# A change to a kernel

A Trainium2 kernel in raw Bass. Each change is traced through the code before it is run; then its result is given, and at the end why.

## The inputs

From the reference program:

~~~python
D_MODEL = 1024
BATCH = 1
SEQ = 256
DEPTH = 2
N_A_LAYERS = DEPTH // 2
N_B_LAYERS = DEPTH - N_A_LAYERS
POOL_WINDOWS = (2, 4, 8, 16)
N_POOL_GROUPS = len(POOL_WINDOWS)
POOL_GROUP = D_MODEL // N_POOL_GROUPS
N_HEADS = 16
QK_NOPE_DIM = 128
QK_ROPE_DIM = 64
QK_DIM = QK_NOPE_DIM + QK_ROPE_DIM
V_DIM = 128
Q_LORA_RANK = 256
KV_LORA_RANK = 128
ROPE_THETA = 10000.0
Q_BLOCK = 128
D_FF = 2816
RMS_EPS = 1e-6
N_EVEN = (DEPTH + 1) // 2
N_ODD = DEPTH // 2
N_NORMS = 6
D_FF_2 = ((8 * D_MODEL // 3 + 127) // 128) * 128
FFN_RES = 0.5
SB_HEADS = 8
SB_HEAD_DIM = 64
SB_WIDTH = SB_HEADS * SB_HEAD_DIM
SB_BLOCK = 128
CONV_CH = D_MODEL // 2
CONV_WIDTH = 31
EVEN_IN = 3 * SB_WIDTH + 2 * CONV_CH
EVEN_OUT = SB_WIDTH + CONV_CH
GLA_HEADS = 4
GLA_KEY = D_MODEL // 2
GLA_VAL = D_MODEL
GLA_DK = GLA_KEY // GLA_HEADS
GLA_DV = GLA_VAL // GLA_HEADS
GATE_RANK = 16
GATE_TAU = 16.0
GLA_CHUNK = 64
ODD_IN = 2 * GLA_KEY + 2 * GLA_VAL + GATE_RANK
NORM_EPS = 1e-6
def setup_inputs(seed=0):
    out = dict(first_inputs(seed))
    for name, value in second_inputs(seed + 1).items():
        if name != "x":
            out[name + "_2"] = value
    return out
def setup_inputs(seed=0):
    import zlib
    import numpy as np
    out = dict(_drawn_inputs(seed))
    spreads = {}
    factors = {'ffn_pre_norm': 2.786,
     'ffn_post_norm': 3.488,
     'kv_in_norm': 7.073,
     'ckv_norm': 7.119,
     'q_lora_norm': 8.0,
     'conv_ln_b_2': 3.471,
     'gla_b_gate_2': 8.0}
    for name, (base, spread) in spreads.items():
        noise = np.random.default_rng([zlib.crc32(name.encode()), seed]).standard_normal(out[name].shape)
        drawn = base * np.exp(spread * noise) if base else spread * noise
        out[name] = __import__('jax').numpy.asarray(drawn.astype(out[name].dtype))
    for name, factor in factors.items():
        out[name] = (out[name] * factor).astype(out[name].dtype)
    return out
~~~

## The kernel

This version passes the check below. Parts that the changes do not touch are left out, as marked.

~~~python
import concourse.bass as bass
from concourse import mybir
from contextlib import ExitStack
P = 128
TOKENS, D, F = 256, 1024, 2816
TT = TOKENS // P
KD = D // P
NF = F // P
HEADS, ROPE, NOPE = 16, 64, 128
GROUP = 4
SB_PAIRS = 4
CONV_W, CONV_TILES = 31, 4
PE_TAPS = (0, 3, 3, 3)
# ... lines 14 to 23 left out
COL = {name: KD * i for i, name in enumerate(PRE_GAINS)}
# ... lines 25 to 30 left out
ROW_USERS = ("pool", "final", "ffn4", "hyb", "ffn5", "ffn6", "gla", "ffn7")
def stage_plan(stages):
    plan, at = [], dict(a=0, b=0, update=0, norm=0, square=0, xt=0, ffn=0, row=0, y=0, scaled=0, deferred=0, turned=0)
    for kind, i in stages:
        name = kind + str(i) if kind == "ffn" else kind
        second = kind in ("hyb", "gla") or (kind == "ffn" and i >= 4)
        reuse = bool(plan) and plan[-1]["kind"] == "kv"
        late = kind == "ffn" and not reuse
# ... lines 39 to 45 stand in the diff
        s["norm_post"] = s["norm_mid"] + mid
        s["square_mid"] = at["square"] + pre * (1 if late else 2)
        s["square_post"] = s["square_mid"] + (0 if kind == "kv" else mid)
        plan.append(s)
        at["a"] += A_TILES[kind]
        at["b"] += B_TILES.get(kind, 0)
        at["norm"] += pre + mid + (2 if second else 0)
        at["square"] = s["square_post"] + (4 if second else 0)
# ... lines 54 to 62 left out
def build(nc, wa, wb, x, cols_in, rows_in, ident_in, trig_in, pool_in, penal_in, sb_in, gla_in, gate_in, taps_in,
# ... lines 64 to 66 left out
    plan, total = stage_plan(stages)
# ... lines 68 to 70 left out
    with ctx:
        def sb(name, shape, dt=f32):
            return ctx.enter_context(nc.sbuf_tensor(name, shape, dt))
        def sem(name):
            return ctx.enter_context(nc.semaphore(name))
        rawA = [sb(f"rawA{i}", [P, 2048]) for i in range(2)]
        rawB = [sb(f"rawB{i}", [P, 1024]) for i in range(2)]
        hiA = [sb(f"hiA{i}", [P, 2048], f32r) for i in range(2)]
        loA = [sb(f"loA{i}", [P, 2048], f32r) for i in range(2)]
# ... lines 80 to 82 left out
        xs = sb("xs", [P, TT, D])
# ... lines 84 to 88 left out
        xh = sb("xh", [P, KD, TOKENS], f32r)
        xl = sb("xl", [P, KD, TOKENS], f32r)
        flag = sb("flag", [P, 2])
        half_line = sb("half_line", [P, 8])
        act_s = sb("act_s", [P, 2, TOKENS])
# ... lines 94 to 112 left out
        X = ctx.enter_context(nc.psum_tensor("X", [P, 4, 512], f32))
        Y = ctx.enter_context(nc.psum_tensor("Y", [P, 4, 512], f32))
# ... lines 115 to 144 left out
        root = arena[:, 12000:12000 + TOKENS]
# ... lines 146 to 211 left out
        a_hi, a_lo, a_free = sem("a_hi"), sem("a_lo"), sem("a_free")
        head_loaded, head_hi, head_lo = [sem("head_loaded0"), sem("head_loaded1")], sem("head_hi"), sem("head_lo")
        b_hi, b_lo, b_free = sem("b_hi"), sem("b_lo"), sem("b_free")
        x_loaded, const_loaded = [sem("x_loaded0"), sem("x_loaded1")], sem("const_loaded")
# ... lines 216 to 222 stand in the diff
        diag_done, xt_psum, xh_done, xl_done = sem("diag_done"), sem("xt_psum"), sem("xh_done"), sem("xl_done")
        oh_done, ol_done = sem("oh_done"), sem("ol_done")
        y_part, h_done = sem("y_part"), sem("h_done")
        root_psum, root_done, gate_scaled, up_scaled = (sem(n) for n in ("root_psum", "root_done", "gate_scaled", "up_scaled"))
        vec_chain = sem("vec_chain")
        gate_psum, up_psum, silu_done = sem("gate_psum"), sem("up_psum"), sem("silu_done")
        prod_done, prod_hi, prod_lo = sem("prod_done"), sem("prod_hi"), sem("prod_lo")
        out_done = sem("out_done")
# ... lines 231 to 261 left out
        def head_gain(k):
            at = COL["gla_ng"] + k % 2
# ... lines 264 to 276 left out
        def bank_view(tile, *dims):
            names = "abcd"[:len(dims)]
            spec = "p (" + " ".join(names) + ") -> p " + " ".join(names)
            return tile[:, :].rearrange(spec, **dict(zip(names, dims)))
        def wait_y(engine, s, t, half=1):
            engine.wait_ge(y_part, 4 * s["y"] + 2 * t + half + 1)
        def wait_h(engine, s, t, half=1):
# ... lines 284 to 290 stand in the diff
        def _(sp):
            def load_A(n, p, first=False):
                if not first:
                    sp.wait_ge(a_lo, n - 1)
                sp.dma_start(rawA[p][:, :], wa[n]).then_inc(a_loaded[p], 16)
            def load_B(n, p, first=False):
                if not first:
# ... lines 298 to 303 left out
            sp.dma_start(rawA[0][:, 0:512], wa[0][:, 0:512]).then_inc(head_loaded[0], 16)
            sp.dma_start(rawA[0][:, 512:D], wa[0][:, 512:D]).then_inc(head_loaded[1], 16)
            sp.dma_start(rawA[0][:, D:2 * D], wa[0][:, D:2 * D]).then_inc(a_loaded[0], 16)
# ... lines 307 to 335 left out
            for t in range(TT):
                sp.wait_ge(h_done, 4 * (total["update"] - 1) + 2 * t + 2)
# ... lines 338 to 340 left out
        def _(pool):
            nc.gpsimd.memset(minus_half[:, :], -0.5).then_inc(half_set, 1)
            nc.gpsimd.memset(flag[:, 0:1], 0.0).then_inc(a_free, 2)
            nc.gpsimd.memset(flag[:, 1:2], 0.0).then_inc(b_free, 2)
            pool.wait_ge(half_set, 1)
            def load_row(r):
# ... lines 347 to 349 left out
                if r >= 2:
                    before = [s for s in plan if s["name"] == ROW_USERS[r - 2]][0]
                    pool.wait_ge(h_done, 4 * before["update"] + 4)
# ... lines 353 to 355 left out
            for s in plan:
# ... lines 357 to 364 left out
                def sum_power(n, square):
                    sums_taken[0] += 1
                    pool.wait_ge(ms_done, square)
# ... lines 368 to 446 left out
        def _(act):
# ... lines 448 to 452 left out
            def split_A(n, p, part=None):
                if isinstance(n, int) and n >= NA:
                    return
                if part != 1 or isinstance(n, int) and n == 0:
                    act.wait_ge(a_loaded[p], loads(n, p))
                    act.wait_ge(a_free, n + 1)
                cut = slice(0, 2 * D) if part is None else slice(D * part, D * part + D)
                ins = nc.scalar.activation(hiA[p][:, cut], rawA[p][:, cut], ACT.Copy)
                if part != 0:
                    ins.then_inc(a_hi, 1)
                return ins
            def head_quarter(q):
# ... lines 465 to 468 left out
                if q == 0:
                    act.wait_ge(a_free, 1)
                cut = slice(512 * q, 512 * q + 512)
                nc.scalar.activation(hiA[0][:, cut], rawA[0][:, cut], ACT.Copy
                                     ).then_inc(a_hi if q == 3 else head_hi, 1)
# ... lines 474 to 477 left out
            def mean_square(n, src, junk, scale, part=0):
                nc.scalar.activation(junk, src, ACT.Square, scale=scale,
                                     accum_out=ms[:, n, part:part + 1]).then_inc(ms_done, 1)
# ... lines 481 to 490 left out
            def xt_hi(s, gain, ks=range(KD)):
                for k in ks:
                    act.wait_ge(xt_psum, KD * s["turned"] + (k + 1 if k < 4 else KD))
                    if k >= 6:
                        act.wait_ge(xl_done, KD * s["xt"] + k - 1)
                    nc.scalar.activation(xh[:, k, :], x_slot(k), ACT.Copy,
                                         scale=cols[:, COL[gain] + k:COL[gain] + k + 1]).then_inc(xh_done, 1)
                    if s["a"] == 0 and k in HEAD_AFTER:
                        head_quarter(HEAD_AFTER.index(k))
            def second_hi(kv, gain, ks):
                for k in ks:
                    act.wait_ge(xl_done, KD * kv["xt"] + (k + 1 if k < 4 else KD))
# ... lines 503 to 506 left out
            def norm_out(s):
                for t in range(TT):
                    for half in range(2):
# ... lines 510 to 512 left out
                        junk = (act_s, act_h)[half].rearrange("p a b -> p (a b)")
                        mean_square(s["norm_post"] + t, Y[:, 2 * t + half, :], junk, D ** -0.5, half)
            def ffn(s):
                a, b, e = s["a"], s["b"], NF * s["ffn"]
                warm(ACT.Silu)
                if a == 0:
# ... lines 519 to 534 stand in the diff
                        if a:
                            split_A(a + 2, a % 2, 0)
                        if s["late"]:
                            act.wait_ge(root_psum, s["deferred"] + 1)
                            nc.scalar.activation(root, Y[:, 0, 0:TOKENS], ACT.Copy).then_inc(root_done, 1)
                        if s["reuse"]:
# ... lines 541 to 544 left out
                    if s["late"]:
                        act.wait_ge(gate_scaled, NF * s["deferred"] + 1 + f)
                        nc.scalar.activation(act_s[:, p, :], act_s[:, p, :], ACT.Silu).then_inc(silu_done, 1)
                    else:
                        act.wait_ge(gate_psum, e + 1 + f)
                        nc.scalar.activation(act_s[:, p, :], X[:, 2 * p, 0:TOKENS], ACT.Silu).then_inc(silu_done, 1)
# ... lines 551 to 579 left out
            def latent_square():
                act.wait_ge(kv_psum, 1)
                nc.scalar.activation(kv_sq, Y[:, 2, 0:TOKENS], ACT.Square, scale=P ** -0.5).then_inc(kv_squared, 1)
            def latent_root():
                act.wait_ge(kv_root, 1)
                nc.scalar.activation(kv_r, Y[:, 1, 0:TOKENS], ACT.Copy).then_inc(kv_root_out, 1)
# ... lines 586 to 588 left out
            def mla(s):
# ... lines 590 to 769 left out
            def gla(s):
# ... lines 771 to 822 left out
                for u in range(6):
                    if u not in (0, 3):
                        gate_exp(u)
                    if u == 2:
                        warm(ACT.Silu)
                        for t in range(TT):
                            act.wait_ge(gr_psum, t + 1)
                            act.wait_ge(rstd_done, s["norm"] + t + 1)
                            nc.scalar.activation(g_r[:, t, :], y_tile(t), ACT.Silu,
                                                 scale=rstd[:, s["norm"] + t:s["norm"] + t + 1]).then_inc(gr_done, 1)
# ... lines 833 to 849 left out
                def cat_parts(i):
                    for k in (2 * i, 2 * i + 1):
                        act.wait_ge(gcat_psum, i + 1)
                        nc.scalar.activation(xh[:, k, :], x_pair(k), ACT.Copy, scale=head_gain(k)).then_inc(cat_hi, 1)
# ... lines 854 to 866 left out
            act.wait_ge(half_set, 1)
# ... lines 868 to 874 left out
        def _(dve):
            nc.vector.memset(xs[:, 0, 0:P], 0.0).then_inc(zero_set, 1)
            chain = [0]
            def head_quarter(q):
                if q == 3:
                    dve.wait_ge(a_hi, 1)
                else:
                    dve.wait_ge(head_hi, q + 1)
                cut = slice(512 * q, 512 * q + 512)
                nc.vector.tensor_tensor(loA[0][:, cut], rawA[0][:, cut], hiA[0][:, cut].bitcast(f32), ALU.subtract
                                        ).then_inc(a_lo if q == 3 else head_lo, 1)
# ... lines 886 to 890 left out
            def split_A(n, p):
                if isinstance(n, int) and n >= NA:
                    return
# ... lines 894 to 899 stand in the diff
                                        ALU.subtract).then_inc(b_lo, 1)
            def add_eps(n, square, halves=True):
                dve.wait_ge(ms_done, square)
                nc.vector.tensor_scalar(ms_eps[:, n:n + 1], ms[:, n, 0:1], ms[:, n, 1:2] if halves else EPS,
                                        EPS if halves else None, ALU.add, *([ALU.add] if halves else [])
                                        ).then_inc(eps_done, 1)
            def norm_in(s, dst=None, src=None):
                for t in range(TT):
                    n = s["norm"] + t
                    if t and s["kind"] != "pool":
                        add_eps(n, s["square"] + 2 * t + 2)
                    dve.wait_ge(rstd_done, n + 1)
                    nc.vector.tensor_scalar((dst or diag)(t), src(t) if src else ident[:, :], rstd[:, n:n + 1],
                                            None, ALU.mult).then_inc(diag_done, 1)
            def xt_lo(s, gain, ks=range(KD)):
                for k in ks:
                    dve.wait_ge(xh_done, KD * s["xt"] + k + 1)
# ... lines 917 to 933 left out
            def update(s, factor):
                if not s["second"]:
                    for t in range(TT):
                        for half in range(2):
                            cut = HALF[half]
                            wait_y(dve, s, t, half)
                            nc.vector.scalar_tensor_tensor(h[:, t, cut], Y[:, 2 * t + half, :], factor, h[:, t, cut],
                                                           ALU.mult, ALU.add).then_inc(h_done, 1)
# ... lines 942 to 944 left out
                def weighted(t, half):
                    cut = HALF[half]
                    dve.wait_ge(ms_done, s["square_post"] + 2 * t + half + 1)
                    link(nc.vector.scalar_tensor_tensor(xs[:, t, cut], Y[:, 2 * t + half, :], factor, gain[:, cut],
                                                        ALU.mult, ALU.mult), now=False)
                def add(t, half):
                    cut, n = HALF[half], s["norm_post"] + t
                    dve.wait_ge(vec_chain, chain0 + 2 * t + half + 1)
                    dve.wait_ge(rstd_done, n + 1)
                    nc.vector.scalar_tensor_tensor(h[:, t, cut], xs[:, t, cut], rstd[:, n:n + 1], h[:, t, cut],
                                                   ALU.mult, ALU.add).then_inc(h_done, 1)
                weighted(0, 0)
# ... lines 957 to 965 stand in the diff
                if s["reuse"]:
# ... lines 967 to 973 stand in the diff
                    dve.wait_ge(a_hi, 2)
                    nc.vector.tensor_tensor(loA[1][:, D:2 * D], rawA[1][:, D:2 * D],
                                            hiA[1][:, D:2 * D].bitcast(f32), ALU.subtract).then_inc(a_lo, 1)
                else:
# ... lines 978 to 994 stand in the diff
                        dve.wait_ge(up_scaled, NF * s["deferred"] + 1 + f)
                        up = act_h[:, p, :]
                    if first and s["reuse"]:
                        latent_norm()
                    dve.wait_ge(silu_done, e + 1 + f)
                    dve.wait_ge(up_psum, e + 1 + f)
                    nc.vector.tensor_tensor(act_h[:, p, :], act_s[:, p, :], up, ALU.mult
                                            ).then_inc(prod_done, 1)
                    dve.wait_ge(prod_hi, e + 1 + f)
                    nc.vector.tensor_tensor(act_hl[:, p, :], act_h[:, p, :], act_hh[:, p, :].bitcast(f32),
                                            ALU.subtract).then_inc(prod_lo, 1)
# ... lines 1006 to 1017 left out
            def pooling(s):
# ... lines 1019 to 1023 left out
                for t in range(TT):
                    for half in range(2):
                        cut = HALF[half]
                        wait_y(dve, s, t, half)
                        link(nc.vector.tensor_tensor(xs[:, t, cut], Y[:, 2 * t + half, :], gain[:, cut], ALU.mult))
                        nc.vector.tensor_tensor(h[:, t, cut], xs[:, t, cut], h[:, t, cut], ALU.add).then_inc(h_done, 1)
            def final(s):
                gain = wait_row(s)
                for t in range(TT):
                    n = s["norm"] + t
                    if t:
                        add_eps(n, s["square"] + 2 * t + 2)
                    dve.wait_ge(rstd_done, n + 1)
                    for half in range(2):
                        cut = HALF[half]
                        nc.vector.scalar_tensor_tensor(h[:, t, cut], h[:, t, cut], rstd[:, n:n + 1], gain[:, cut],
                                                       ALU.mult, ALU.mult).then_inc(h_done, 1)
            def rotate(out_ap, straight, swapped, tmp, done):
                chain[0] += 2
                nc.vector.tensor_tensor(tmp[:, 0, :], straight, trig[:, 0, :], ALU.mult).then_inc(vec_chain, 1)
                nc.vector.tensor_tensor(tmp[:, 1, :], swapped, trig[:, 1, :], ALU.mult).then_inc(vec_chain, 1)
                dve.wait_ge(vec_chain, chain[0])
                nc.vector.tensor_tensor(out_ap, tmp[:, 0, :], tmp[:, 1, :], ALU.add).then_inc(done, 1)
# ... lines 1047 to 1054 left out
            def latent_keys():
                dve.wait_ge(phase_loaded["mla"], 32)
                dve.wait_ge(kv_psum, 2)
                chain[0] += 2
                nc.vector.tensor_tensor(kv_rot[:, 0, :], Y[:, 3, 0:TOKENS], trig[:, 0, :], ALU.mult).then_inc(vec_chain, 1)
                nc.vector.tensor_tensor(kv_rot[:, 1, :], Y[:, 3, TOKENS:512], trig[:, 1, :], ALU.mult).then_inc(vec_chain, 1)
# ... lines 1061 to 1066 left out
            def latent_eps(s):
                n = s["norm_mid"]
                dve.wait_ge(kv_var, 1)
                nc.vector.tensor_scalar(ms_eps[:, n:n + TT], Y[:, 0, 0:2 * TT:2], EPS, None, ALU.add).then_inc(kv_eps, 1)
# ... lines 1071 to 1078 left out
            def mla(s):
# ... lines 1080 to 1098 left out
                def ahead(g):
# ... lines 1100 to 1147 left out
            def hyb(s):
# ... lines 1149 to 1177 left out
                def gate(c):
# ... lines 1179 to 1253 left out
            def gla(s):
# ... lines 1255 to 1292 left out
                def cat_parts(i):
                    for k in (2 * i, 2 * i + 1):
                        dve.wait_ge(cat_hi, cat0 + 2 * i + 2)
                        nc.vector.scalar_tensor_tensor(xl[:, k, :], x_pair(k), head_gain(k), xh[:, k, :].bitcast(f32),
                                                       ALU.mult, ALU.subtract).then_inc(cat_lo, 1)
                def decayed(u):
# ... lines 1299 to 1307 left out
                    nc.vector.tensor_tensor(g_xq[:, :, :], g_e[:, :, :], q, ALU.mult).then_inc(gx_done, 1)
# ... lines 1309 to 1357 left out
        def _(pe):
            owed = []
            def say(ins):
                if owed:
                    ins.then_inc(owed.pop(0), 1)
                return ins
            def mm(*args, **kw):
                return say(nc.tensor.matmul(*args, **kw))
            def by_weights(out_ap, wh, wl, k, first, last, th=xh, tl=xl):
                mm(out_ap, wh, th[:, k, :], start=first, stop=False)
                mm(out_ap, wh, tl[:, k, :], start=False, stop=False)
                return mm(out_ap, wl, th[:, k, :], start=False, stop=last)
            def by_tokens(out_ap, ah, al, wh, wl, first, last):
                mm(out_ap, ah, wh, start=first, stop=False)
                mm(out_ap, ah, wl, start=False, stop=False)
                return mm(out_ap, al, wh, start=False, stop=last)
# ... lines 1374 to 1380 stand in the diff
                    pe.wait_ge(diag_done, 2 * s["scaled"] + t + 1)
                before = plan[plan.index(s) - 1] if s["update"] else None
                idle = ((0, 0), (0, 0))
                if s["raw"] and before and before["second"]:
# ... lines 1385 to 1391 stand in the diff
                        wait_h(pe, s, t, 1)
                    if s["raw"]:
                        if k == 0:
                            keep_busy(idle[t][0])
                            wait_h(pe, s, t, 0)
# ... lines 1397 to 1406 stand in the diff
                else:
                    pe.wait_ge(xl_done, KD * s["xt"] + k + 1)
            def wait_A(n):
                pe.wait_ge(a_lo, n + 1)
            def column_block(n, j, width, out_ap):
                wh = bank_view(hiA[n % 2], width, KD, P)
                wl = bank_view(loA[n % 2], width, KD, P)
# ... lines 1414 to 1416 left out
            def first_block(s, out_ap, other_ap, done, other_done, between=None):
                n = s["a"]
                for j, dst in enumerate((out_ap, other_ap)):
                    if n:
                        wait_A(n)
                    wh, wl = bank_view(hiA[n % 2], 2, KD, P), bank_view(loA[n % 2], 2, KD, P)
                    for k in range(KD):
                        if n == 0 and k % 4 == 0:
                            if j and k:
                                wait_A(0)
                            else:
                                pe.wait_ge(head_lo, 2 * j + k // 4 + 1)
                        if j == 0:
                            wait_x(s, k)
                        ins = by_weights(dst, wh[:, j, k, :], wl[:, j, k, :], k, k == 0, k == KD - 1,
                                         tokens_h(s), tokens_l(s))
                    if j or done:
                        ins.then_inc(other_done if j else done, 1)
                    if j == 0 and between:
                        between()
                owed.append(a_free)
            def row_tile(n, k0, rows, width, act_of, dst, first, last, marks=False, between=None, last_half=None):
                wh = bank_view(hiA[n % 2], rows, width)
                wl = bank_view(loA[n % 2], rows, width)
                for t in range(TT):
                    for half in range(width // 512):
                        if t and half and last_half:
                            last_half()
                        for r in range(rows):
                            ah, al = act_of(k0 + r)
# ... lines 1447 to 1449 left out
                        if marks:
                            ins.then_inc(y_part, 1)
# ... lines 1452 to 1455 left out
                else:
                    ins.then_inc(a_free, 1)
            def x_of(k):
                return xh[:, k, :], xl[:, k, :]
            def y_half(t, half):
                return Y[:, 2 * t + half, :]
            def ffn(s):
                a, b, e = s["a"], s["b"], NF * s["ffn"]
                def latent_variance():
                    ones = cols[:, COL["ones"]:COL["ones"] + 2]
                    pe.wait_ge(kv_squared, 1)
                    for t in range(TT):
                        ins = mm(Y[:, 0, 2 * t:2 * t + 2], kv_sq[:, P * t:P * t + P], ones, start=True, stop=True)
                    ins.then_inc(kv_var, 1)
                def latent_roots():
                    n = plan[plan.index(s) - 1]["norm_mid"]
                    pe.wait_ge(rstd_done, n + TT)
                    for t in range(TT):
                        ins = mm(Y[:, 1, P * t:P * t + P], rstd[:, n + t:n + t + 1].broadcast_to([P, P]), ident[:, :],
# ... lines 1475 to 1482 stand in the diff
                    pa = (a + p) % 2
                    wh, wl = bank_view(hiA[pa], 2, KD, P), bank_view(loA[pa], 2, KD, P)
                    for k in range(KD):
                        if k == (2 if s["reuse"] else 5 if a else 6) and between:
# ... lines 1487 to 1492 stand in the diff
                        n = s["norm"] + t
                        pe.wait_ge(rstd_done, n + 1)
                        ins = mm(Y[:, 0, P * t:P * t + P], rstd[:, n:n + 1].broadcast_to([P, P]), ident[:, :],
                                 start=True, stop=True)
                    ins.then_inc(root_psum, 1)
                def gate_up(f, p, fresh=False):
                    if fresh and a == 0:
                        pe.wait_ge(head_lo, 4)
                    else:
                        pe.wait_ge(a_lo, a + f + 1)
                    if not fresh:
                        pe.wait_ge(prod_done, e - 1 + f)
                    block_of(f, p, 0, (roots if s["late"] else latent_roots) if fresh else None)
                    if fresh and a == 0:
                        pe.wait_ge(a_lo, 2)
                    block_of(f, p, 1)
                    owed.append(a_free)
                def down_half(p, t, half, first=False, last=False):
                    pb = (b + p) % 2
                    sl = slice(512 * half, 512 * half + 512)
                    out_ap, ah, al = y_half(t, half), act_hh[:, p, P * t:P * t + P], act_hl[:, p, P * t:P * t + P]
                    wh, wl = hiB[pb][:, sl], loB[pb][:, sl]
                    if not (t and half):
                        return by_tokens(out_ap, ah, al, wh, wl, first, last)
                    mm(out_ap, ah, wh, start=first, stop=False)
                    mm(out_ap, ah, wl, start=False, stop=False)
                    mm(out_ap[:, 0:256], al, wh[:, 0:256], start=False, stop=False)
                    return mm(out_ap[:, 256:512], al, wh[:, 256:512], start=False, stop=last)
                def down(f, p, first=False):
                    pe.wait_ge(b_lo, b + 1 + f)
                    pe.wait_ge(prod_lo, e + 1 + f)
                    for t in range(TT):
# ... lines 1525 to 1533 stand in the diff
                down(0, 0, first=True)
                with pe.Fori(1, NF // 2 - 1) as j:
                    gate_up(2 * j, 0)
                    down(2 * j - 1, 1)
                    gate_up(2 * j + 1, 1)
                    down(2 * j, 0)
                gate_up(NF - 2, 0)
                down(NF - 3, 1)
                gate_up(NF - 1, 1)
                pe.wait_ge(b_lo, b + NF - 1)
                pe.wait_ge(prod_lo, e + NF - 1)
                for half in range(2):
                    down_half(0, 0, half)
                down_half(0, 1, 0)
                pe.wait_ge(b_lo, b + NF)
# ... lines 1549 to 1557 stand in the diff
                    g = k // 2
                    if t == 0:
                        mm(x_slot(k), h[:, 0, P * k:P * k + P], pool_s(0)[:, POOL_REACH * g:POOL_REACH * g + POOL_REACH],
                           start=True, stop=False)
# ... lines 1562 to 1576 left out
                wh = bank_view(hiA[n % 2], 4, 2, 256)
                wl = bank_view(loA[n % 2], 4, 2, 256)
                for t in range(TT):
                    for g in range(4):
                        if t == 0:
                            wait_x(s, 2 * g + 1)
                        for r in range(2):
                            ah, al = x_of(2 * g + r)
# ... lines 1585 to 1587 left out
                        if g % 2:
                            ins.then_inc(y_part, 1)
                owed.append(a_free)
            def latent(s):
                transposes(s, 0)
                transposes(s, 1)
                for j in range(2):
                    n = s["a"] + j
                    wait_A(n)
                    wh = bank_view(hiA[n % 2], 4, 512)
                    wl = bank_view(loA[n % 2], 4, 512)
                    for q in range(3):
                        dst = Y[:, 2, 0:TOKENS] if q == 0 else Y[:, 3, TOKENS * (q - 1):TOKENS * q]
                        for r in range(4):
# ... lines 1602 to 1604 left out
                            sl = slice(P * q, P * q + P)
                            ins = by_weights(dst, wh[:, r, sl], wl[:, r, sl], k, k == 0 and q < 2, k == KD - 1 and q != 1)
                        if j == 1 and q != 1:
                            ins.then_inc(kv_psum, 1)
# ... lines 1609 to 1616 stand in the diff
                def values(g):
                    m = b + g
                    pe.wait_ge(b_lo, m + 1)
                    for t in range(TT):
                        bank(g, t)
                        ins = by_tokens(X[:, t, :], ckvh[:, P * t:P * t + P], ckvl[:, P * t:P * t + P],
                                        hiB[m % 2][:, 512:1024], loB[m % 2][:, 512:1024], True, True)
# ... lines 1624 to 1636 stand in the diff
                values(0)
                pe.wait_ge(cqs_done, 2)
                for k in range(2):
                    for t in range(TT):
# ... lines 1641 to 1726 left out
                pe.wait_ge(phase_loaded["mla"], 32)
# ... lines 1728 to 1735 left out
                def last_but_one():
                    weigh(HEADS - 2)
                    pe.wait_ge(mo_lo, HEADS - 2)
                def last():
                    weigh(HEADS - 1)
                for j in range(8):
                    wait_A(a + 5 + j)
                    if j == 1:
                        transpose_p(HEADS - 1)
# ... lines 1745 to 1751 stand in the diff
                transposes(s, 1)
                first_block(s, X[:, 0, 0:TOKENS], X[:, 0, TOKENS:512], None, sg_psum)
                pe.wait_ge(phase_loaded["hyb"], 16)
                def taps(c):
                    pe.wait_ge(sgated, c + 1)
                    for j in range(PE_TAPS[c]):
                        at = P * (sum(PE_TAPS[:c]) + j)
                        ins = mm(pair_bank(c)[:, 0:TOKENS], s_taps[:, at:at + P], tap(c, j)[0],
# ... lines 1760 to 1770 left out
                def values(n, j, between=None):
                    wait_A(n)
                    wh, wl = bank_view(hiA[n % 2], 4, 512), bank_view(loA[n % 2], 4, 512)
                    for t in range(TT):
                        for r in range(4):
                            ah, al = x_of(4 * j + r)
# ... lines 1777 to 1852 left out
                def roots():
# ... lines 1854 to 1864 left out
                for j in range(4):
                    wait_A(a + 10 + j)
                    pe.wait_ge(cat_lo, 2 * j + 2)
                    row_tile(a + 10 + j, 2 * j, 2, D, x_of, y_half, j == 0, j == 3, marks=j == 3,
                             between=(last_pairs, roots, None, None)[j])
                    if j == 0:
                        variances()
# ... lines 1872 to 1879 stand in the diff
                    wait_A(a + i)
                    column_block(a + i, 0, 2, X[:, i, 0:TOKENS])
                    column_block(a + i, 1, 2, X[:, i, TOKENS:512]).then_inc(gqk_psum, 1)
                    owed.append(a_free)
                pe.wait_ge(b_lo, b + 1)
                wh, wl = bank_view(hiB[b % 2], KD, P), bank_view(loB[b % 2], KD, P)
                for k in range(KD):
                    ins = by_weights(Y[:, 0, 0:TOKENS], wh[:, k, :], wl[:, k, :], k, k == 0, k == KD - 1)
# ... lines 1888 to 1902 left out
                def value_tile(n, j, mark, freed=None):
                    wait_A(n)
                    wh, wl = bank_view(hiA[n % 2], 2, D), bank_view(loA[n % 2], 2, D)
                    for t in range(TT):
                        if freed:
                            pe.wait_ge(freed, t + 1)
                        for half in range(2):
                            for r in range(2):
                                ah, al = x_of(2 * j + r)
# ... lines 1912 to 1986 left out
                def output_quarter(n, t, half):
                    wh, wl = bank_view(hiA[n % 2], 2, D), bank_view(loA[n % 2], 2, D)
                    for r in range(2):
                        ah, al = x_of(r)
# ... lines 1991 to 2020 left out
def shape_constants():
# ... lines 2022 to 2037 left out
    before = (i[:, None] < i[None, :]).astype(np.float32)
# ... lines 2039 to 2043 left out
        half = 64 >> v
# ... lines 2045 to 2055 left out
def lay_out(w):
# ... lines 2057 to 2070 left out
    for kind, i in STAGES:
# ... lines 2072 to 2127 left out
    gate = np.concatenate([w["gla_w_gate_2"][0], w["gla_b_gate_2"], np.zeros((P - 17, 512), np.float32)])
# ... lines 2129 to 2132 left out
    return dict(wa=wa, wb=wb, x=w["x"].reshape(TT, P, D), cols=cols, rows=rows, ident=ident, trig=trig, pool=pool,
                causal=causal, sb=sbc, gla=gla, gate=gate, taps=taps.reshape(P, -1))
# ... lines 2135 to 2147 left out
~~~

## The check

Each version is built for the chip and then run in the instruction-level simulator with its race detector on. The run must end, and the outputs must be finite and agree with the reference within bounds. A version can fail by a data race, a semaphore race, a deadlock, NaN or inf, wrong values, a read of memory that it has not written, or a refusal by the build. The simulator fills memory that was never written with NaN and refuses most reads of bytes that still belong to an earlier tile. The race detector takes semaphore waits and drains, with what follows from them, as order. Queue order serves between TensorE's matmuls and transposes, except in the row-tile case below; on another engine it does not order a compute instruction's write after an earlier compute instruction's read, whatever the distance. It also counts as data races, when nothing orders them, two engines on one PSUM bank and 32-partition quadrant, reads included; two matmuls from different row tiles of one tiling mode into one bank and quadrant; and two Pool instructions in which different Q7 cores both read or both write the same 16 partitions, the cores being counted from each operand's start partition. A wait on an engine's compute instruction covers its earlier compute instructions. Most reads of SBUF or PSUM bytes last written under another tensor's name are refused, padding included.

## Change 1, to the kernel above

~~~diff
--- before.py
+++ after.py
@@ -39,7 +39,12 @@
         raw = late or kind in ("mla", "gla")
         mixers = [p["kind"] for p in plan if p["kind"] != "final"]
         ahead = bool(mixers) and mixers[-1] == "ffn"
-        s = dict(at, kind=kind, i=i, name=name, second=second, reuse=reuse, late=late, raw=raw, ahead=ahead)
+        before = plan[-1] if plan else None
+        crossed = bool(before) and before["second"]
+        early = raw and bool(before) and not crossed and before["kind"] in ("ffn", "mla")
+        opened = late and bool(plan)
+        s = dict(at, kind=kind, i=i, name=name, second=second, reuse=reuse, late=late, raw=raw, ahead=ahead,
+                 crossed=crossed, early=early, opened=opened)
         pre = 0 if reuse else 2
         mid = {"kv": 2, "mla": 2, "hyb": 2, "gla": 8}.get(kind, 0)
         s["norm_mid"] = at["norm"] + pre
@@ -216,7 +221,7 @@
         ident_loaded, zero_set, gain_loaded = sem("ident_loaded"), sem("zero_set"), sem("gain_loaded")
         phase_loaded = {k: sem(f"{k}_loaded") for k in ("pool", "mla", "hyb", "gla")}
         row_loaded = [sem("row_loaded0"), sem("row_loaded1")]
-        half_set = sem("half_set")
+        half_set, half_hi, half_lo = sem("half_set"), sem("half_hi"), sem("half_lo")
         ms_done, eps_done, rstd_done = sem("ms_done"), sem("eps_done"), sem("rstd_done")
         ln_eps = sem("ln_eps")
         sum_eps = sem("sum_eps")
@@ -284,7 +289,8 @@
             if s["update"] == 0:
                 engine.wait_ge(x_loaded[t], 16)
             else:
-                engine.wait_ge(h_done, 4 * (s["update"] - 1) + 2 * t + half + 1)
+                place = 2 * half + t if s["crossed"] else 2 * t + half
+                engine.wait_ge(h_done, 4 * (s["update"] - 1) + place + 1)
         HALF = [slice(0, 512), slice(512, 1024)]
         HEAD_AFTER = (0, 3, 5, 7)
         @block.sync
@@ -519,16 +525,26 @@
                     act.wait_ge(gain_loaded, 16)
                 if s["reuse"]:
                     latent_square()
-                if a and not s["ahead"]:
+                def token_square(t):
+                    mean_square(s["norm"] + t, h[:, t, :], xs[:, t, :], D ** -0.5)
+                halved = s["early"] and not s["ahead"]
+                if halved:
+                    wait_h(act, s, 0)
+                    token_square(0)
+                elif a and not s["ahead"]:
                     split_A(a + 1, (a + 1) % 2)
                 if not s["reuse"]:
                     xt_hi(s, s["name"])
                 if a == 0:
                     split_A(1, 1, 0).then_inc(head_hi, 1)
                     split_A(1, 1, 1)
-                if s["late"]:
-                    for t in range(TT):
-                        mean_square(s["norm"] + t, h[:, t, :], xs[:, t, :], D ** -0.5)
+                if halved:
+                    split_A(a + 1, (a + 1) % 2, 0).then_inc(half_hi, 1)
+                    token_square(1)
+                    split_A(a + 1, (a + 1) % 2, 1)
+                elif s["late"]:
+                    token_square(0)
+                    token_square(1)
                 split_B(b, b % 2)
                 def step(f, p, first=False, last=False):
                     if first:
@@ -894,6 +910,10 @@
                 dve.wait_ge(a_hi, n + 1)
                 nc.vector.tensor_tensor(loA[p][:, :], rawA[p][:, :], hiA[p][:, :].bitcast(f32),
                                         ALU.subtract).then_inc(a_lo, 1)
+            def half_A(n, part, done):
+                p, cut = n % 2, slice(D * part, D * part + D)
+                nc.vector.tensor_tensor(loA[p][:, cut], rawA[p][:, cut], hiA[p][:, cut].bitcast(f32),
+                                        ALU.subtract).then_inc(done, 1)
             def split_B(n, p):
                 dve.wait_ge(b_hi, n + 1)
                 nc.vector.tensor_tensor(loB[p][:, :], rawB[p][:, :], hiB[p][:, :].bitcast(f32),
@@ -957,9 +977,9 @@
                 weighted(0, 1)
                 add(0, 0)
                 weighted(1, 0)
-                add(0, 1)
                 weighted(1, 1)
                 add(1, 0)
+                add(0, 1)
                 add(1, 1)
             def ffn(s):
                 a, b, e = s["a"], s["b"], NF * s["ffn"]
@@ -967,7 +987,18 @@
                     latent_keys()
                 else:
                     xt_lo(s, s["name"])
-                if a == 0:
+                halved = s["early"] and not s["ahead"]
+                if s["opened"]:
+                    add_eps(s["norm"], s["square"] + 1, halves=False)
+                if halved:
+                    dve.wait_ge(half_hi, 1)
+                    half_A(a + 1, 0, half_lo)
+                if s["opened"]:
+                    add_eps(s["norm"] + 1, s["square"] + 2, halves=False)
+                if halved:
+                    dve.wait_ge(a_hi, a + 2)
+                    half_A(a + 1, 1, a_lo)
+                elif a == 0:
                     dve.wait_ge(head_hi, 4)
                     nc.vector.tensor_tensor(loA[1][:, 0:D], rawA[1][:, 0:D], hiA[1][:, 0:D].bitcast(f32), ALU.subtract
                                             ).then_inc(head_lo, 1)
@@ -978,17 +1009,19 @@
                     split_A(a + 1, (a + 1) % 2)
                 if s["reuse"]:
                     latent_eps(plan[plan.index(s) - 1])
-                if s["late"]:
+                if s["late"] and not s["opened"]:
                     for t in range(TT):
                         add_eps(s["norm"] + t, s["square"] + t + 1, halves=False)
                 def step(f, p, first=False, last=False):
                     split_B(b + f, (b + p) % 2)
-                    up = X[:, 2 * p + 1, 0:TOKENS]
+                    gate, up = X[:, 2 * p, 0:TOKENS], X[:, 2 * p + 1, 0:TOKENS]
+                    if first and s["opened"]:
+                        gate, up = Y[:, 2, 0:TOKENS], Y[:, 3, 0:TOKENS]
                     if s["late"]:
                         if first:
                             dve.wait_ge(root_done, s["deferred"] + 1)
                         dve.wait_ge(gate_psum, e + 1 + f)
-                        nc.vector.tensor_tensor(act_s[:, p, :], X[:, 2 * p, 0:TOKENS], root, ALU.mult
+                        nc.vector.tensor_tensor(act_s[:, p, :], gate, root, ALU.mult
                                                 ).then_inc(gate_scaled, 1)
                         dve.wait_ge(up_psum, e + 1 + f)
                         nc.vector.tensor_tensor(act_h[:, p, :], up, root, ALU.mult).then_inc(up_scaled, 1)
@@ -1374,7 +1407,7 @@
             def keep_busy(n, dst=X[:, 3, 384:512]):
                 for _ in range(n):
                     nc.tensor.transpose(dst, ident[:, :], ident[:, :])
-            def transposes(s, t):
+            def transposes(s, t, ks=range(KD)):
                 if t == 0 and s["kind"] == "hyb":
                     keep_busy(34)
                 if not s["raw"]:
@@ -1385,7 +1418,7 @@
                     idle = ((6, 7), (5, 2))
                 if s["late"] and before and before["kind"] == "final":
                     idle = ((14, 2), (8, 0))
-                for k in range(KD):
+                for k in ks:
                     dst, src = x_slot(k)[:, P * t:P * t + P], h[:, t, P * k:P * k + P]
                     if k == 3 and s["raw"]:
                         keep_busy(idle[t][1])
@@ -1397,10 +1430,39 @@
                         ins = nc.tensor.transpose(dst, src, ident[:, :])
                     else:
                         ins = nc.tensor.matmul(dst, src, diag(t), start=True, stop=True)
-                    if k == 0:
+                    if k == 0 and t == 0:
                         say(ins)
                     if t == TT - 1:
                         ins.then_inc(xt_psum, 1)
+            def residual(s):
+                if s["crossed"]:
+                    for ks in (range(0, 3), range(3, KD)):
+                        for t in range(TT):
+                            transposes(s, t, ks)
+                else:
+                    if not s["early"]:
+                        transposes(s, 0)
+                    transposes(s, 1)
+            def following(s):
+                n = plan.index(s) + 1
+                if n < len(plan) and plan[n]["early"]:
+                    transposes(plan[n], 0)
+            def opening(s, out_aps, done):
+                n = s["a"]
+                wait_A(n)
+                wh, wl = bank_view(hiA[n % 2], 2, KD, P), bank_view(loA[n % 2], 2, KD, P)
+                for k in range(KD):
+                    pe.wait_ge(xh_done, KD * s["xt"] + k + 1)
+                    for j in range(2):
+                        mm(out_aps[j], wh[:, j, k, :], xh[:, k, :], start=k == 0, stop=False)
+                        mm(out_aps[j], wl[:, j, k, :], xh[:, k, :], start=False, stop=False)
+                for k in range(KD):
+                    wait_x(s, k)
+                    for j in range(2):
+                        ins = mm(out_aps[j], wh[:, j, k, :], xl[:, k, :], start=False, stop=k == KD - 1)
+                        if k == KD - 1:
+                            ins.then_inc(done[j], 1)
+                owed.append(a_free)
             def wait_x(s, k=KD - 1):
                 if s["reuse"]:
                     pe.wait_ge(ol_done, k + 1)
@@ -1475,8 +1537,7 @@
                                  start=True, stop=True)
                     ins.then_inc(kv_root, 1)
                 if not s["reuse"]:
-                    transposes(s, 0)
-                    transposes(s, 1)
+                    residual(s)
                 if a == 0:
                     keep_busy(12, Y[:, 3, 384:512])
                 def block_of(f, p, j, between=None):
@@ -1487,6 +1548,27 @@
                             between()
                         ins = by_weights(X[:, 2 * p + j, 0:TOKENS], wh[:, j, k, :], wl[:, j, k, :], k,
                                          k == 0, k == KD - 1, tokens_h(s), tokens_l(s))
+                    ins.then_inc((gate_psum, up_psum)[j], 1)
+                def block_late(f, p, j, between=None):
+                    pa = (a + p) % 2
+                    wh, wl = bank_view(hiA[pa], 2, KD, P), bank_view(loA[pa], 2, KD, P)
+                    out_ap = X[:, 2 * p + j, 0:TOKENS]
+                    halved = s["early"] and not s["ahead"] and j == 0
+                    if halved:
+                        pe.wait_ge(half_hi, 1)
+                    else:
+                        pe.wait_ge(a_hi, a + f + 1)
+                    for k in range(KD):
+                        mm(out_ap, wh[:, j, k, :], xh[:, k, :], start=k == 0, stop=False)
+                        mm(out_ap, wh[:, j, k, :], xl[:, k, :], start=False, stop=False)
+                    if halved:
+                        pe.wait_ge(half_lo, 1)
+                    else:
+                        pe.wait_ge(a_lo, a + f + 1)
+                    for k in range(KD):
+                        if k == 2 and between:
+                            between()
+                        ins = mm(out_ap, wl[:, j, k, :], xh[:, k, :], start=False, stop=k == KD - 1)
                     ins.then_inc((gate_psum, up_psum)[j], 1)
                 def roots():
                     for t in range(TT):
@@ -1525,9 +1607,15 @@
                         for half in range(2):
                             ins = down_half(p, t, half, first)
                     ins.then_inc(b_free, 1)
-                first_block(s, X[:, 0, 0:TOKENS], X[:, 1, 0:TOKENS], gate_psum, up_psum,
-                            latent_variance if s["reuse"] else None)
-                gate_up(1, 1, fresh=True)
+                if s["opened"]:
+                    opening(s, (Y[:, 2, 0:TOKENS], Y[:, 3, 0:TOKENS]), (gate_psum, up_psum))
+                    block_late(1, 1, 0, roots)
+                    block_late(1, 1, 1)
+                    owed.append(a_free)
+                else:
+                    first_block(s, X[:, 0, 0:TOKENS], X[:, 1, 0:TOKENS], gate_psum, up_psum,
+                                latent_variance if s["reuse"] else None)
+                    gate_up(1, 1, fresh=True)
                 if s["reuse"]:
                     pe.wait_ge(ckv_lo, 1)
                     pe.wait_ge(k_rope_done, 2)
@@ -1549,9 +1637,10 @@
                 pe.wait_ge(prod_lo, e + NF)
                 for half in range(2):
                     down_half(1, 0, half, last=True).then_inc(y_part, 1)
+                down_half(1, 1, 0, last=True).then_inc(y_part, 1)
                 down_half(0, 1, 1).then_inc(b_free, 1)
-                for half in range(2):
-                    down_half(1, 1, half, last=True).then_inc(y_part, 1)
+                following(s)
+                down_half(1, 1, 1, last=True).then_inc(y_part, 1)
                 owed.append(b_free)
             def pooling(s):
                 def mixed(k, t):
@@ -1609,8 +1698,7 @@
                     owed.append(a_free)
             def mla(s):
                 a, b = s["a"], s["b"]
-                transposes(s, 0)
-                transposes(s, 1)
+                residual(s)
                 def bank(g, c):
                     if 4 * g + c // 2:
                         pe.wait_ge(mproj_free[c % 2], 4 * g + c // 2)
@@ -1624,13 +1712,15 @@
                         ins.then_inc(mproj_psum, 1)
                 wait_A(a)
                 wh, wl = bank_view(hiA[a % 2], KD, 256), bank_view(loA[a % 2], KD, 256)
+                for k in range(KD):
+                    pe.wait_ge(xh_done, KD * s["xt"] + k + 1)
+                    for t in range(TT):
+                        mm(Y[:, 2 + t, 0:256], xh[:, k, P * t:P * t + P], wh[:, k, :], start=k == 0, stop=False)
+                        mm(Y[:, 2 + t, 0:256], xh[:, k, P * t:P * t + P], wl[:, k, :], start=False, stop=False)
                 for t in range(TT):
                     for k in range(KD):
-                        if t == 0:
-                            wait_x(s, k)
-                        ah, al = x_of(k)
-                        ins = by_tokens(Y[:, 2 + t, 0:256], ah[:, P * t:P * t + P], al[:, P * t:P * t + P],
-                                        wh[:, k, :], wl[:, k, :], k == 0, k == KD - 1)
+                        wait_x(s, k)
+                        ins = mm(Y[:, 2 + t, 0:256], xl[:, k, P * t:P * t + P], wh[:, k, :], start=False, stop=k == KD - 1)
                     ins.then_inc(cq_psum, 1)
                 owed.append(a_free)
                 pe.wait_ge(k_rope_done, 2)
@@ -1745,7 +1835,8 @@
                     if j == 7:
                         pe.wait_ge(mo_lo, HEADS)
                     row_tile(a + 5 + j, 2 * j, 2, D, lambda i: (oh(i), ol(i)), y_half, j == 0, j == 7,
-                             marks=j == 7, between={0: last_but_one, 1: last}.get(j))
+                             marks=j == 7, between={0: last_but_one, 1: last}.get(j),
+                             last_half=(lambda: following(s)) if j == 7 else None)
             def hyb(s):
                 a = s["a"]
                 transposes(s, 0)
@@ -1872,8 +1963,7 @@
             def gla(s):
                 a, b = s["a"], s["b"]
                 cat0 = KD if "hyb" in kinds else 0
-                transposes(s, 0)
-                transposes(s, 1)
+                residual(s)
                 first_block(s, X[:, 0, 0:TOKENS], X[:, 0, TOKENS:512], None, gqk_psum)
                 pe.wait_ge(phase_loaded["gla"], 32)
                 def head_in(i):
~~~

### Trace

1. The diff, in order.
- `stage_plan`: new flags `crossed`, `early`, `opened`.
- Semaphores `half_hi` and `half_lo` are added.
- `wait_h`: place becomes `2 * half + t` when `s["crossed"]`.
- ACT `ffn`: squares of `h` into `xs` are moved; the split of A tile a+1 is cut in two (`half_hi`).
- DVE: `half_A` is added. `update`: `add(0, 1)` moves behind `add(1, 0)`. `ffn`: earlier `add_eps`, half splits, first gate/up read from Y banks 2 and 3.
- PE: `transposes` takes `ks`; `residual`, `following`, `opening`, `block_late` are added. The `ffn` tail order changes, `mla` gets hi/lo passes and a `last_half`, and `gla` uses `residual`.

2. `update` for second stages. New order of adds: (0,0), (1,0), (0,1), (1,1), each `.then_inc(h_done, 1)`. With base 4u, h_done reaches 4u+1 after (t0, half 0), 4u+2 after (t1, half 0), 4u+3 after (t0, half 1), 4u+4 after (t1, half 1). The old order put (0,1) at 4u+2. Inside, `add` waits `vec_chain, chain0 + 2 * t + half + 1`. The links run (0,0), (0,1), (1,0), (1,1), giving 1, 2, 3, 4, so each wait still names its own product.

3. Do the consumers of h_done follow the new order? `wait_h` does: for `crossed`, place is 0 for (0,0), 1 for (1,0), 2 for (0,1), 3 for (1,1), plus 1. That matches step 2 when the stage before is second. The Pool row load waits `4 * before["update"] + 4`, the full count, which closes for any order.

4. One more consumer does not go through `wait_h`: the output on SP, `for t in range(TT): sp.wait_ge(h_done, 4 * (total["update"] - 1) + 2 * t + 2)`. The diff leaves it alone. For t=0 it waits for 4u+2, for t=1 for 4u+4, u being the last updating stage. Which stage is that? `ROW_USERS` ends `"hyb", "ffn5", "ffn6", "gla", "ffn7"`, and rows are loaded in that order with two in flight (`ROW_USERS[r - 2]`). The `before["kind"] == "final"` case for a late ffn places `final` in front of `ffn4`. So the last update is ffn7, where `second` is true since `i >= 4`, and it takes the reordered path.

5. Values for ffn7: at 4u+2 the finished adds are (0,0) and (1,0). `h[:, 0, 512:1024]` is written only by `add(0, 1)`, which raises the count to 4u+3. The transfer behind the t=0 wait is in lines 338 to 340, left out. A wait by t with the threshold 2t+2 was, in the old order, exactly the completion of both halves of token tile t; what it guards is therefore the output of `h[:, t, :]`. With the new order that DMA reads the second half of tile 0 while or before DVE writes it. Can another wait stand between? SP's next printed threshold, 4u+4, belongs to t=1 and follows the t=0 transfer. SP and DVE have no queue order between them.

6. Could the first four adds finish together and hide it? The DMA starts once 4u+2 is met; `add(0, 1)` is issued straight after `add(1, 0)`, and nothing makes SP wait for it. Between SP's transfer and DVE's `add(0, 1)` the race detector counts only semaphore waits and drains, so the pair is unordered on every schedule. The values might also be stale.

7. `residual` for `crossed`: ks 0..2 for t=0 then t=1, then 3..7 for each. ks 0..3 lie in half 0 and need counts 1 and 2; 4..7 need 3 and 4. `keep_busy` at k=3 writes `X[:, 3, 384:512]`, columns of the t=1 part of the last slot if slots are 256 wide in order; t=1 k=7 is written after it. `say(ins)` now fires only at k=0, t=0, so an owed increment goes once. No fault here on the printed lines.

8. `following`: in an ffn tail it comes after y_part marks (0,0), (0,1), (1,0). The next stage's t=0 transposes wait for `h_done` up to 4u+2, which DVE reaches from the first two marks alone (`early` needs `not crossed`, so the plain path of `update`). The final `down_half(1, 1, 1)` is issued after, and y_part keeps its order. No cycle. In `mla`, `last_half` runs at t=1, half=1; lines 1447 to 1449 are left out, but `ins.then_inc(y_part, 1)` stands per half.

9. `halved`: early, late, and not ahead, so it fits an ffn whose preceding mixer list does not end in ffn: the ffn after `mla`. `half_hi` and `half_lo` are waited at 1, so one such stage is assumed; `early` (`before["kind"] in ("ffn", "mla")`) and the `mixers[-1] == "ffn"` test allow only that after mla. ACT increments `half_hi` on part 0 and `a_hi` on part 1; DVE waits `half_hi` 1, then `a_hi` a+2, giving `a_lo` once. PE's j=0 block reads columns 0..1023 of the tile after `half_hi` and `half_lo`, which is what part 0 covers. Closed.

10. `opening` writes Y banks 2 and 3. All `h` updates are awaited by the transposes in front, so DVE's Y reads for the previous update are over. Hi passes wait `xh_done`, lo passes `wait_x`. `block_late` then overwrites X banks 2 and 3, whose x slots DVE has finished reading once the last `xl_done` was met. `down(0, 0, first=True)` rewrites Y only after `prod_lo` e+1, which follows DVE's reads of gate and up in `step`. The accumulation groups use separate banks, so each `start` clears only its own bits, as the Trainium skill's PSUM page gives for the zero region.

11. `mla`: two groups on Y banks 2 and 3, started at k=0 and stopped at the last lo pass; separate banks again. Every xl is awaited by `wait_x`. Closed.

12. Weighing: the one fault is the output wait of step 4, certain on every schedule, met at the end of the run. The earlier stages look ordered. The residual doubt is the left-out DMA lines and whether the last stage is ffn7. The detector should report a DMA read of `h[:, 0, 512:1024]` against DVE's `add(0, 1)`; stale output values would be second to that. The forecast is a data race.

Verdict before the run: it fails with a data race (chance of passing: 5 in 100).

### Result

The version failed with a data race.

~~~text
RaceCondition: Single-core race (core 0)
READ(h) without proper synchronization with prior op WRITE(h) which is DVE instruction #1645, but this READ is only synchronized with DVE instructions through #1644. The current op is SDMA packets on HWDGE queue of SP (qSPDynamicHW) engines 0,1,2,3,4,5,6,7,8,9,10,11,12,13,14,15 (#410 on engine 0).
Prior Instruction I-4568 : DVE TensorScalarPtr wait:S[rstd_done]>=51 out=[dt.float32@h_set+512:[[2048, 128], [1, 512]]] in=[dt.float32@xs_set+512:[[2048, 128], [1, 512]], dt.float32@rstd_set+50:[[52, 128], [1, 1]], dt.float32@h_set+512:[[2048, 128], [1, 512]]] op0=AluOpType.mult reverse0=False op1=AluOpType.add reverse1=False apply_transpose=False is_tensor_scalar_addr=False is_scalar_tensor_tensor=True is_tensor_tensor_scan=False negate_second_output=False  update:S[h_done]++1
Current Instruction I-514 :  SP DMACopy wait:S[h_done]>=50 out=[dt.float32@out_set:[[1024, 128], [1, 1024]]] in=[dt.float32@h_set:[[2048, 128], [1, 1024]]] queue=qSPDynamicHW mode=Copy oob_is_err=True cce_op=AluOpType.bypass single_packet=False ant_dge_precooked=True  update:S[out_done]+=16
~~~

## Trying a fix

Steps 4 and 5 found it: the SP DMACopy waits `h_done` >= 50, which is 4·12+2, and the unordered write at `h_set+512` is `add(0, 1)`, now third. The wait needs 51 for tile 0 and 52 for tile 1.

~~~diff
--- before.py
+++ after.py
@@ -341,5 +341,5 @@
                         load_A(n, n % 2)
             for t in range(TT):
-                sp.wait_ge(h_done, 4 * (total["update"] - 1) + 2 * t + 2)
+                sp.wait_ge(h_done, 4 * (total["update"] - 1) + t + 3)
                 sp.dma_start(out[t], h[:, t, :]).then_inc(out_done, 16)
             sp.wait_ge(out_done, 32)
~~~

At 51 both halves of tile 0 are written, and at 52 all four adds are done, so each output read is ordered after its writes. The thresholds also cover the plain order, and neither exceeds the final count, so no deadlock arises. The read that failed comes near the end of the run, which leaves little for this fault to have hidden: mainly the comparison of values, where the changed matmul order only regroups sums. Chance of passing: 93 in 100.

The patched version passed the check.

The run confirms that output waits on the third and fourth adds order both transfers after their writes, and that the values stay within bounds; the patched version was not run on a chip. The patch cures the fault. It keeps the new order for every second stage; under that order tile 0's transfer can no longer start before `add(1, 0)`, as it could in the earlier kernel. No other printed wait on `h_done` needs the same mending.

## Why change 1 failed

A wait on a counting semaphore orders a read of a buffer after its writes only if the threshold cannot be met before the last of those writes is done. In the earlier kernel `add(0, 1)` was the second add, so `2 * t + 2` named the end of a whole tile.

The message supplies the deciding rule: the read is covered only as far as the add before the missing one. The Trainium skill's architecture page calls unsynchronised concurrent access to the same memory a real hazard, so a chip could send out stale values (not run).

The trace in hindsight. The forecast was right. Step 4 decided it, by testing SP's unchanged `2 * t + 2` against the new order of step 2; step 5 named the exact half.

Step 5 rested on left-out lines for the extent of the output DMA, and step 4 inferred that the last update is a second stage. The message settles both: the read spans 1024 columns of tile 0, and the prior write is the `rstd`-scaled add.

Step 7's condition, slots 256 wide in order, does not fit the printed code: `xt_hi` reads slots 0 to 3 each at its own `xt_psum` count, so with two of them in one bank its read of slot 0 would race with the transpose into slot 1 in the kernel that passed. Step 8 left lines before the marks unseen, and step 9 assumed a single halved stage. The patched version keeps those parts of the change, so under this check they raised no failure; no run tested any of them alone.

To carry over. When the order of increments on a counting semaphore is changed, list every wait on it, including the final output transfer on another queue, and recompute which write each threshold now stands for.
